# A change to a kernel

A Trainium2 kernel in raw Bass. Each change is traced through the code before it is run; then its result is given, and at the end why.

## The inputs

From the reference program:

~~~python
D_MODEL = 2048
BATCH = 1
SEQ = 256
DEPTH = 1
N_MIXERS = 2
EPS = 1e-6
ML_HEADS = 8
ML_DQK = 128
ML_DV = 256
ML_CHUNK = 64
GATE_CAP = 15.0
SW_HEADS = 32
SW_KV_HEADS = 4
SW_HEAD_DIM = 64
SW_WINDOW = 128
SW_BLOCK = 128
D_FF = 5632
CONV_WIDTH = 3
kernel_name = "hybrid_mlstm_swa_convffn_adaln"
_drawn_inputs = setup_inputs
def setup_inputs(seed: int = 0) -> dict:
    key = jax.random.key(seed)
    ks = jax.random.split(key, 24)
    D, F = D_MODEL, D_FF
    H = ML_HEADS
    ml_in = 2 * H * ML_DQK + 2 * H * ML_DV + 2 * H
    sw_in = (SW_HEADS + 2 * SW_KV_HEADS) * SW_HEAD_DIM
    def nrm(k, shape, scale):
        return jax.random.normal(k, shape, jnp.float32) * scale
    f_bias = jnp.linspace(3.0, 6.0, H, dtype=jnp.float32)
    gate_bias = jnp.concatenate([nrm(ks[4], (H,), 0.1), f_bias + nrm(ks[5], (H,), 0.1)])
    return {
        "x": nrm(ks[0], (BATCH, SEQ, D), 1.0),
        "c": nrm(ks[1], (BATCH, D), 1.0),
        "l0_w_mod": nrm(ks[2], (D, 6 * D), 0.5 * D ** -0.5),
        "l0_b_mod": nrm(ks[3], (6 * D,), 0.01),
        "l0_w_in": nrm(ks[6], (D, ml_in), D ** -0.5),
        "l0_gate_bias": gate_bias,
        "l0_h_norm": 1.0 + nrm(ks[7], (H * ML_DV,), 0.02),
        "l0_w_out": nrm(ks[8], (H * ML_DV, D), (H * ML_DV) ** -0.5),
        "l0_w_up": nrm(ks[9], (D, 2 * F), D ** -0.5),
        "l0_conv_w": nrm(ks[10], (CONV_WIDTH, 2 * F), CONV_WIDTH ** -0.5),
        "l0_conv_b": nrm(ks[11], (2 * F,), 0.01),
        "l0_w_down": nrm(ks[12], (F, D), F ** -0.5),
        "l1_w_mod": nrm(ks[13], (D, 6 * D), 0.5 * D ** -0.5),
        "l1_b_mod": nrm(ks[14], (6 * D,), 0.01),
        "l1_w_qkv": nrm(ks[15], (D, sw_in), D ** -0.5),
        "l1_q_norm": 1.0 + nrm(ks[16], (SW_HEAD_DIM,), 0.02),
        "l1_k_norm": 1.0 + nrm(ks[17], (SW_HEAD_DIM,), 0.02),
        "l1_sinks": nrm(ks[18], (SW_HEADS,), 1.0),
        "l1_w_out": nrm(ks[19], (SW_HEADS * SW_HEAD_DIM, D), (SW_HEADS * SW_HEAD_DIM) ** -0.5),
        "l1_w_up": nrm(ks[20], (D, 2 * F), D ** -0.5),
        "l1_conv_w": nrm(ks[21], (CONV_WIDTH, 2 * F), CONV_WIDTH ** -0.5),
        "l1_conv_b": nrm(ks[22], (2 * F,), 0.01),
        "l1_w_down": nrm(ks[23], (F, D), F ** -0.5),
    }
def setup_inputs(seed=0):
    import zlib
    import numpy as np
    out = dict(_drawn_inputs(seed))
    spreads = {}
    factors = {'l0_b_mod': 4.938, 'l0_h_norm': 78.974, 'l0_conv_b': 87.613}
    for name, (base, spread) in spreads.items():
        noise = np.random.default_rng([zlib.crc32(name.encode()), seed]).standard_normal(out[name].shape)
        drawn = base * np.exp(spread * noise) if base else spread * noise
        out[name] = __import__('jax').numpy.asarray(drawn.astype(out[name].dtype))
    for name, factor in factors.items():
        out[name] = (out[name] * factor).astype(out[name].dtype)
    return out
~~~

## The kernel

This version passes the check below. Parts that the changes do not touch are left out, as marked.

~~~python
import concourse.bass as bass
from concourse import mybir
from contextlib import ExitStack
def hybrid_mlstm_convffn_adaln_kernel(nc, x_d, c_d, w_mod, b_mod, w_in, gate_bias, h_norm, w_out,
                                      w_up, conv_w, conv_b, w_down, out_d):
    f32 = mybir.dt.float32
    f32r = mybir.dt.float32r
    ALU = mybir.AluOpType
    ACT = mybir.ActivationFunctionType
    ds = bass.ds
    P = 128
    SEQ, D = x_d.shape[1], x_d.shape[2]
    TB = SEQ // P
    KT = D // P
    H = gate_bias.shape[0] // 2
    DV = h_norm.shape[0] // H
    DK = (w_in.shape[1] - 2 * H * DV - 2 * H) // (2 * H)
    F = w_down.shape[0]
    FT = F // P
    COL_K, COL_V, COL_O, COL_G = H * DK, 2 * H * DK, 2 * H * DK + H * DV, 2 * H * DK + 2 * H * DV
    EPS, GATE_CAP = 1e-6, 15.0
    QUARTER = 512
    UNIT = D
    HALF = UNIT // 2
    assert (TB, KT, DK, DV, H) == (2, 16, 128, 256, 8) and FT == 44
    K_FIRST = 6
    PAIRS = (K_FIRST // 2, (KT - K_FIRST) // 2)
# ... lines 28 to 31 left out
    STRIPS = len(PASS[0])
    V_PASS1 = STRIPS * PAIRS[0]
    V_VO = V_PASS1 + 4 * PAIRS[1]
    V_OUT = V_PASS1 + STRIPS * PAIRS[1]
    STRIP_COL = {"K": COL_K, "Q": 0, "V": COL_V, "O": COL_O}
# ... lines 37 to 44 left out
    F_TILE = [0, 16, 32]
    OUT_ORDER = [(0, 0), (0, 1), (0, 2), (1, 0), (1, 1), (1, 2), (0, 3), (1, 3)] \
        + [(q, g) for q in (2, 3) for g in range(4)]
# ... lines 48 to 55 stand in the diff
    WIDE = (85, 128)
    MODS_ALONE = 2 * KT
    MOD_SLOT = [V_PASS1 + p for p in (5, 7, 8, 10, 12, 13, 15, 17, 18)] \
        + [V_VO + e for e in (0, 1, 3, 4, 6, 8, 9, 11, 13, 14, 16, 18, 19, 21, 23, 24, 26, 28, 29, 31, 33, 34,
                              36, 38)] \
        + [V_OUT + f for f in (2, 4, 5, 7, 9, 10, 12, 13, 15, 17, 19, 21, 23, 26, 28)]
# ... lines 62 to 72 left out
    GROUP = 3 * P
# ... lines 74 to 77 left out
    with ExitStack() as ctx:
        def sem(name):
            return ctx.enter_context(nc.semaphore(name))
        KB = 1024
        BASE = (nc.sbuf_base + 63) // 64 * 64
        def place(name, shape, offset, dt=f32):
            return nc.alloc_sbuf_tensor_at(name, shape, dt, offset=BASE + offset)
# ... lines 85 to 90 left out
        w_hi = place("w_hi", [P, 4, HALF], 48 * KB, f32r)
        w_lo = place("w_lo", [P, 4, HALF], 64 * KB, f32r)
        acc = place("acc", [P, 2, D], 80 * KB)
        g_bc = place("g_bc", [P, D], 96 * KB)
# ... lines 95 to 100 left out
        mod_wide = place("mod_wide", [P, 2, D], 136 * KB)
# ... lines 102 to 104 left out
        xn0 = place("xn0", [P, TB, D], 152 * KB)
        v = place("v", [P, H, TB, DV + 1], 168 * KB)
        o_lo = place("o_lo", [P, KT * SEQ], 168 * KB, f32r)
        act_lo = place("act_lo", [P, 16 * SEQ], 168 * KB, f32r)
        V_END = 168 * KB + 4 * H * TB * (DV + 1)
# ... lines 110 to 116 stand in the diff
        hn_rows = place("hn_rows", [KT, P], 96 * KB + 512)
        cv_rows = place("cv_rows", [2 * FT, 4, P], 194 * KB)
        weights = place("weights", [P, 384], 104 * KB)
# ... lines 120 to 133 left out
        y_acc = place("y_acc", [P, TB, D], 184 * KB)
        conv_gate = place("conv_gate", [P, 2, SEQ], 80 * KB)
        conv_val = place("conv_val", [P, 2, SEQ], 82 * KB)
        act_full = place("act_full", [P, 2, SEQ], 84 * KB)
        up_sum = place("up_sum", [P, 2, SEQ], 86 * KB)
# ... lines 139 to 145 stand in the diff
        c_wide = place("c_wide", [P, KT // 4 + 1, P], V_END)
        wg_raw = place("wg_raw", [P, KT, 2 * H], tail + 5 * KB)
        m_row = place("m_row", [H, SEQ], tail + 5 * KB)
        ones_row = place("ones_row", [H, SEQ], tail + 4 * KB)
        y_tmp = place("y_tmp", [P, TB, QUARTER], tail + 2 * KB)
        cT = place("cT", [P, KT], tail + 6144)
        hnT = place("hnT", [P, KT], tail + 6208)
        cvT = place("cvT", [P, 4 * 2 * FT], tail + 6272)
        scale_p = place("scale_p", [P, KT], tail + 7680)
        shift_p = place("shift_p", [P, KT], tail + 7744)
        small = place("small", [P, 14, TB], tail + 7808)
        (ss, ms, rstd, den_sq, h_ss, h_ms, minus_half) = (small[:, n, :] for n in range(7))
        gate_b, gate_b15 = small[0:G_ROWS, 11, 0:1], small[0:G_ROWS, 12, 0:1]
        h_scale = small[:, 13, :]
        ps = ctx.enter_context(nc.psum_tensor("ps", [P, 8, 512], f32))
# ... lines 161 to 178 left out
        half_done = sem("half_done")
# ... lines 180 to 186 left out
        colsum_done = sem("colsum_done")
# ... lines 188 to 191 left out
        sc_made = sem("sc_made")
        sq_made = sem("sq_made")
        ms_made = sem("ms_made")
        rstd_made = sem("rstd_made")
        xn_made = sem("xn_made")
        xT_ready = sem("xT_ready")
        xT_copied = sem("xT_copied")
        ss_summed, eps_set = sem("ss_summed"), sem("eps_set")
        raw_gated, y_gated = sem("raw_gated"), sem("y_gated")
        y_last, z_made, diag_made, rstd_row, t_made = (sem("y_last"), sem("z_made"), sem("diag_made"),
                                                       sem("rstd_row"), sem("t_made"))
# ... lines 203 to 214 left out
        rows_summed, rows_copied = sem("rows_summed"), sem("rows_copied")
# ... lines 216 to 221 left out
        exp_made, probs_made, pv_done = sem("exp_made"), sem("probs_made"), sem("pv_done")
        den_sq_made, h_ss_made, h_ms_made = sem("den_sq_made"), sem("h_ss_made"), sem("h_ms_made")
        h_scale_made = sem("h_scale_made")
# ... lines 225 to 231 stand in the diff
        out_stored = sem("out_stored")
        RAW0 = 8
# ... lines 234 to 257 left out
        def last_parts(q, t):
            return [(0, SEQ), (SEQ, QUARTER)] if (q, t) == (3, 1) else [(0, QUARTER)]
# ... lines 260 to 267 left out
        def first_sum(n, k):
            behind = n == 1 and k >= 2
            c0 = (k - 2 if behind else k) * WIDE[n]
# ... lines 271 to 444 left out
        def _(pool):
# ... lines 446 to 459 left out
            def clear_acc(n):
                nc.gpsimd.memset(acc[:, n % 2, :], 0.0).then_inc(acc_cleared, 1)
                pool.wait_ge(acc_cleared, n + 1)
                col = MOD_ORDER[n]
# ... lines 464 to 476 left out
            for n in range(4):
                for j in range(2):
                    src = wg_raw[:, 4 * n:4 * n + 4, j * H:(j + 1) * H]
                    hi = wg[:, n, j, :].rearrange("p (k h) -> p k h", h=H)
                    lo = wg[:, n, 2 + j, :].rearrange("p (k h) -> p k h", h=H)
# ... lines 482 to 490 left out
            def head(h):
                pool.wait_ge(h_ms_made, 2 * h + 2)
                wait_from_1(pool, gated_made, 2 * h)
                nc.gpsimd.tensor_tensor(h_scale, h_ms, minus_half, ALU.pow).then_inc(h_scale_made, 1)
# ... lines 495 to 522 left out
            def add_y(i):
                for t in range(TB):
                    pool.wait_ge(y_scaled, 4 + 2 * i + t + 1)
                    part = x[:, t, ds(i * QUARTER, QUARTER)]
                    nc.gpsimd.tensor_tensor(part, part, y_tmp[:, t, :], ALU.add).then_inc(x_added, 1)
# ... lines 528 to 539 stand in the diff
                        pair = F_TILE[n] + k
                        part = ds((2 * i + k) * SEQ, SEQ)
                        pool.wait_ge(silu_made, 2 * i + pair + 1)
                        pool.wait_ge(conv_done, 4 * i + 2 * pair + 2)
                        nc.gpsimd.tensor_tensor(act_full[:, k, :], conv_gate[:, k, :],
                                                conv_val[:, k, :], ALU.mult).then_inc(prod_made, 1)
                        pool.wait_ge(prod_made, 2 * i + pair + 1)
                        pool.wait_ge(act_hi_made, 2 * i + pair + 1)
                        nc.gpsimd.tensor_tensor(act_lo[:, part], act_full[:, k, :],
                                                act_hi[:, part].bitcast(f32), ALU.subtract)\
                                 .then_inc(pair_done, 1)
                if n == 1:
                    store_gate(1)
                    pool.wait_ge(y_scaled, 4 + 8)
                    spread_gate(1)
        @block.scalar
        def _(act):
            def split_hi(v, plus=0):
# ... lines 558 to 561 left out
                elif v % 2 == 0:
                    act.wait_ge(raw_in[v // 2 % 4], 16 * ((v - V_OUT) // 8 + 1) + 2 * plus)
                if v >= 2 * U_LAST:
                    act.wait_ge(raw_gated, 2 * (v - 2 * U_LAST) + 2)
                nc.scalar.activation(w_hi[:, v % 4, :], raw_half(v), ACT.Copy).then_inc(w_hi_made, 1)
            def first_hi(c):
                act.wait_ge(half_done, V_UP + c - 3)
                if c < 4:
                    act.wait_ge(raw_in[c], 16 * ((V_UP - V_OUT) // 8 + 1))
                nc.scalar.activation(w_hi[:, c % 4, :], raw_half(V_UP + FIRST_HALVES[c]), ACT.Copy)\
                         .then_inc(w_hi_made, 1)
# ... lines 573 to 580 left out
            def sums_of_squares():
                for t in range(TB):
                    nc.scalar.activation(xn0[:, t, :], x[:, t, :], ACT.Square,
                                         accum_out=ss[:, t:t + 1]).then_inc(sq_made, 1)
            def normalise(n):
                act.wait_ge(rstd_made, n + 1)
                for t in range(TB):
                    nc.scalar.activation(xn0[:, t, :], x[:, t, :], ACT.Copy,
                                         scale=rstd[:, t:t + 1]).then_inc(xn_made, 1)
            def copy_xT0():
                for g in range(KT // 2):
                    act.wait_ge(xT_ready, g + 1)
                    nc.scalar.activation(xnT[:, 2 * g:2 * g + 2, :],
                                         ps[:, 4 + g % 4, :].rearrange("p (k t) -> p k t", k=2),
                                         ACT.Copy).then_inc(xT_copied, 1)
# ... lines 596 to 609 left out
            nc.scalar.activation(cT[:], ps[:, 0, 0:KT], ACT.Copy).then_inc(params_made, 1)
            for n in range(2):
                col = MOD_ORDER[n]
# ... lines 613 to 620 left out
            nc.scalar.activation(hnT[:], ps[:, 1, 0:KT], ACT.Copy).then_inc(params_made, 1)
            copy_xT0()
            def scale_shift(n, count, src, out, plus_one):
                act.wait_ge(colsum_done, count)
                if plus_one:
                    nc.scalar.activation(out, src, ACT.Copy, bias=1.0).then_inc(sc_made, 1)
                else:
# ... lines 628 to 634 stand in the diff
            def store_strip(m):
                for b in range(2):
                    nc.scalar.activation(strip_sums(0, m)[b], bank_heads(0, m, b), ACT.Copy)\
                             .then_inc(evac0, 1)
            def seed_strip(m):
                if m == STRIPS:
                    act.wait_ge(evac0, 2 * (STRIPS - 1))
                elif m == STRIPS + 1:
# ... lines 643 to 654 left out
            def gates(e):
# ... lines 656 to 659 left out
                if e == -3:
                    act.wait_ge(g_added, 2)
                    act.wait_ge(gb_scaled, 3)
                    nc.scalar.activation(th[:], g_sum[:], ACT.Tanh, bias=gate_b15,
                                         scale=1.0 / GATE_CAP).then_inc(th_made, 1)
# ... lines 665 to 742 left out
            def attend(e):
# ... lines 744 to 751 left out
                if h is not None:
# ... lines 753 to 756 left out
                    nc.scalar.activation(weights[:, 0:SEQ], m_bc[h][:], ACT.Exp,
                                         bias=a_em[:, 0, h:h + 1], scale=-1.0).then_inc(exp_made, 1)
                    nc.scalar.activation(weights[:, SEQ:SEQ + P], m_bc[h][:, P:SEQ], ACT.Exp,
                                         bias=a_em[:, 1, h:h + 1], scale=-1.0).then_inc(exp_made, 1)
                h = head_at(e, E_PV + 1)
                if h is not None:
# ... lines 763 to 766 left out
                    for t in range(TB):
                        nc.scalar.activation(h_junk[:, t, :], ps[:, 2 + t, 0:DV], ACT.Square,
                                             scale=float(DV) ** -0.5, accum_out=h_ss[:, t:t + 1])\
                                 .then_inc(h_ss_made, 1)
                h = head_at(e, E_HT + 1)
                if h is not None:
                    act.wait_ge(hT_ready, h + 1)
                    for j in range(2):
                        nc.scalar.activation(o_hi[:, (2 * h + j) * SEQ:(2 * h + j + 1) * SEQ],
                                             ps[:, 0, j * SEQ:(j + 1) * SEQ], ACT.Copy,
                                             scale=hnT[:, 2 * h + j:2 * h + j + 1])\
# ... lines 778 to 780 left out
            for p in range(V_VO, V_OUT):
                slot_hi(p)
                if (p - V_VO) % PAIRS[1] == 0:
                    take_strip(STRIPS + 4 + (p - V_VO) // PAIRS[1] - 1)
# ... lines 785 to 790 stand in the diff
                    act.wait_ge(sq_made, TB + 2 * (q - 1) + t + 1)
                nc.scalar.activation(sq_junk[:, t * QUARTER:(t + 1) * QUARTER],
                                     x[:, t, q * QUARTER:(q + 1) * QUARTER], ACT.Square,
                                     scale=float(D) ** -0.5, accum_out=ss_quarter[:, t, q:q + 1])\
                         .then_inc(sq_made, 1)
            def take_z(q):
                act.wait_ge(xT_ready, KT // 2 + q + 1)
                if q == 2:
                    act.wait_ge(mod_done, 2 + 3 * KT)
                for j in range(4):
                    k = 4 * q + j
                    nc.scalar.activation(xnT[:, k, :],
                                         ps[:, 2 + j // 2, (j % 2) * SEQ:(j % 2 + 1) * SEQ],
# ... lines 804 to 818 stand in the diff
                attend(V_OUT + f - V_VO)
                if f == 13:
                    scale_shift(3, 6, turned(1, QUARTER, 4), scale_p[:].rearrange("p (j b) -> p j b", j=4), True)
                    act.wait_ge(sc_made, 6)
                if f == 9:
                    act.wait_ge(scores_made, H)
                    copy_rows(1, 1)
# ... lines 826 to 836 left out
                       .then_inc(cv_in, 16)
            for k in range(KT):
# ... lines 839 to 851 stand in the diff
            def take_y(n, q):
                if n:
                    act.wait_ge(y_seeded, 2 * (4 * (n - 1) + q) + 2)
                for t in range(TB):
                    nc.scalar.activation(y_acc[:, t, q * QUARTER:(q + 1) * QUARTER],
                                         ps[:, 2 * (q % 2) + t, :], ACT.Copy).then_inc(y_taken, 1)
            def seed_y(n, q):
# ... lines 859 to 861 left out
                if n == 2 and q >= 2:
                    act.wait_ge(y_scaled, 4 + 8 + 2 * (q - 2) + 2)
# ... lines 864 to 869 left out
            def take_low(r):
                act.wait_ge(half_done, V_UP + 5 + r)
# ... lines 872 to 875 left out
            def first_tap(r):
                act.wait_ge(up_made, r + 1)
                col = (FT if r % 2 else 0) + r // 2
                nc.scalar.activation((conv_val if r % 2 else conv_gate)[:, r // 2, :], up_sum[:, r % 2, :],
                                     ACT.Identity, bias=cvT[:, ds(col + 3 * 2 * FT, 1)],
                                     scale=cvT[:, ds(col + 2 * 2 * FT, 1)]).then_inc(conv_base, 1)
# ... lines 882 to 898 left out
            for n, tiles in enumerate(CHUNKS):
                with act.Fori(int(n == 0), tiles // 2) as i:
                    for r in range(4):
# ... lines 902 to 904 left out
                        col = 2 * i + (FT if r % 2 else 0) + pair
# ... lines 906 to 918 left out
                        nc.scalar.activation(dst, up_sum[:, r % 2, :], ACT.Identity,
                                             bias=cvT[:, ds(col + 3 * 2 * FT, 1)],
                                             scale=cvT[:, ds(col + 2 * 2 * FT, 1)])\
# ... lines 922 to 943 left out
        def _(dve):
# ... lines 945 to 1118 left out
            def scale_y(yq, unit_end):
                bank = 4 + 2 * (yq % 2)
                dve.wait_ge(half_done, 2 * unit_end + 2)
                dve.wait_ge(g_bc_in, 16)
                for t in range(TB):
                    dve.wait_ge(x_added, 2 * yq + t + 1)
                    nc.vector.tensor_tensor(y_tmp[:, t, :], ps[:, bank + t, :],
                                            g_bc[:, yq * QUARTER:(yq + 1) * QUARTER], ALU.mult)\
                             .then_inc(y_scaled, 1)
            last_cols = slice(3 * QUARTER, 4 * QUARTER)
            def gate_raw(v):
                if v % 2 == 0:
                    dve.wait_ge(raw_in[v // 2 % 4], 16 * ((v - V_OUT) // 8 + 1))
                half = raw_half(v)
                for j in range(2):
                    part = half[:, j * QUARTER:(j + 1) * QUARTER]
                    nc.vector.tensor_tensor(part, part, g_bc[:, last_cols], ALU.mult).then_inc(raw_gated, 1)
            def gate_y():
                dve.wait_ge(g_bc_in, 32)
                dve.wait_ge(y_taken, 2 * 8)
                for t in range(TB):
# ... lines 1140 to 1154 stand in the diff
                for t in range(TB):
                    if t == 0:
                        dve.wait_ge(half_done, 2 * (U_DOWN[2] + 3 * q + 3))
                    dve.wait_ge(x_added, 2 * (4 + q) + t + 1)
                    nc.vector.tensor_tensor(y_tmp[:, t, :], ps[:, 2 * (q % 2) + t, :], g_bc[:, part],
                                            ALU.mult).then_inc(y_scaled, 1)
                    dve.wait_ge(y_scaled, 4 + 2 * (4 + q) + t + 1)
                    nc.vector.tensor_tensor(x[:, t, part], x[:, t, part], y_tmp[:, t, :], ALU.add)\
                             .then_inc(x_added, 1)
            for f in range(31):
                if f < 29:
                    split_lo(V_OUT + f + 3)
                else:
                    first_lo(f - 29)
                attend(V_OUT + f - V_VO)
                if f in (14, 16, 24):
                    q = (14, 16, 24).index(f)
# ... lines 1172 to 1207 stand in the diff
                    normalise(k)
                if k >= 2:
                    shift_lo(k - 2)
# ... lines 1211 to 1215 left out
            def add_g2(tile, plus):
# ... lines 1217 to 1219 left out
                nc.vector.scalar_tensor_tensor(out=acc[:, 1, :], in0=mod_raw[:, 0, :],
                                               scalar=cT[:, ds(tile + plus, 1)], in1=acc[:, 1, :],
                                               op0=ALU.mult, op1=ALU.add).then_inc(mod_done, 1)
            def take_up(n, r, i):
                w, total = 2 * F_TILE[n] + r, up_sum[:, r % 2, :]
                dve.wait_ge(low_taken, 4 * i + w + 1)
                nc.vector.tensor_tensor(total, ps[:, 4 + r, 0:SEQ], total, ALU.add).then_inc(up_made, 1)
            def convolve(n, r, i):
# ... lines 1228 to 1230 left out
                col = 2 * i + (FT if r % 2 else 0) + pair
# ... lines 1232 to 1279 left out
        def _(pe):
            mm = nc.tensor.matmul
# ... lines 1282 to 1290 left out
            def up_unit(u, w, plus=0):
# ... lines 1292 to 1299 left out
                last.then_inc(half_done, 1)
# ... lines 1301 to 1305 left out
                last.then_inc(half_done, 1)
            def b_half(u, half, banks, group, groups, act_hi3, act_lo3, clear=True):
                v = 2 * u + half
                pe.wait_ge(raw_done, RAW0 + v + 1)
                for j in range(2):
                    k = 4 * group + 2 * half + j
                    first, final = k == 0 and clear, k == 4 * groups - 1
                    hi = w_hi[:, v % 4, j * QUARTER:(j + 1) * QUARTER]
                    lo = w_lo[:, v % 4, j * QUARTER:(j + 1) * QUARTER]
                    for t in range(TB):
                        out = ps[:, banks + t, :]
                        s_hi = act_hi3[:, k, t * P:(t + 1) * P]
                        s_lo = act_lo3[:, k, t * P:(t + 1) * P]
                        mm(out, s_hi, hi, start=first, stop=False, skip_group_check=True)
                        mm(out, s_hi, lo, start=False, stop=False, skip_group_check=True)
                        last = mm(out, s_lo, hi, start=False, stop=final, skip_group_check=True)
# ... lines 1322 to 1340 stand in the diff
                for part in range(3):
                    if part == 0:
                        pe.wait_ge(w_hi_made, 1)
                    if part == 1:
                        pe.wait_ge(raw_done, RAW0 + 1)
                    for k in range(2):
                        if part == 0:
                            pe.wait_ge(hm_hi_made, k + 1)
                        if part == 2:
# ... lines 1350 to 1355 left out
                last.then_inc(half_done, 1)
            def in_half(vh):
                n, m, kp = strip_of(vh)
                bank = strip_banks(m)
                first, final = (0, 2 * PAIRS[0] - 1) if n == 0 else (2 * PAIRS[0], KT - 1)
# ... lines 1361 to 1366 left out
                for i in range(2):
# ... lines 1368 to 1372 left out
                    hi = w_hi[:, vh % 4, i * QUARTER:(i + 1) * QUARTER]
                    lo = w_lo[:, vh % 4, i * QUARTER:(i + 1) * QUARTER]
# ... lines 1375 to 1388 left out
                last.then_inc(half_done, 1)
            def transpose_kq(s):
# ... lines 1391 to 1393 left out
                for i in range(4):
                    f = (H if kind == "Q" else 0) + 4 * j + i
                    for t in range(TB):
                        c0 = (i % 2) * SEQ + t * P
                        last = nc.tensor.transpose(ps[:, i // 2, c0:c0 + P], kq_rows[:, f, t, :],
                                                   ident[:])
                last.then_inc(kqT_ready, 1)
            def column_sums(n, bank, first, last_k, start=True):
# ... lines 1402 to 1412 stand in the diff
                    last = mm(ps[32 * j:32 * (j + 1), bank, 0:width], ones[:, 0:32],
                              acc[:, n % 2, c0:c0 + width], start=True, stop=True)
                return last
            def turn_rows(s, bank, width):
                pe.wait_ge(rows_copied, s + 1)
                for b in range(width // P):
                    last = nc.tensor.transpose(ps[:, bank, b * P:(b + 1) * P],
                                               sum_rows[s][:, b * P:(b + 1) * P], ident[:])
                last.then_inc(colsum_done, 1)
# ... lines 1422 to 1428 left out
            def transpose_x0():
                pe.wait_ge(xn_made, TB)
                pe.wait_ge(params_made, 2)
                for g in range(KT // 2):
# ... lines 1433 to 1439 left out
                    last.then_inc(xT_ready, 1)
            pe.wait_ge(consts_made, 4)
            pe.wait_ge(silu_c, 1)
            nc.tensor.transpose(ps[:, 0, 0:KT], c_rows[:], ident[0:KT, 0:KT]).then_inc(params_T, 1)
            pe.wait_ge(still_made, 1)
            pe.wait_ge(hn_in, 16)
            nc.tensor.transpose(ps[:, 1, 0:KT], hn_rows[:], ident[0:KT, 0:KT]).then_inc(params_T, 1)
# ... lines 1447 to 1478 left out
            def gate_sums(k0):
# ... lines 1480 to 1483 left out
                for k in range(k0, k0 + 2):
                    c0 = k // 4 * 4 * F_ROW0 + k % 4 * H
# ... lines 1486 to 1565 left out
            def transpose_quarter(q):
                pe.wait_ge(x_added, 2 + 2 * q + 2)
                if q:
                    pe.wait_ge(z_made, 4 * q)
                else:
                    pe.wait_ge(gated_made, 2 * H)
                for j in range(4):
                    k = 4 * q + j
                    for t in range(TB):
                        c0 = (j % 2) * SEQ + t * P
                        last = nc.tensor.transpose(ps[:, 2 + j // 2, c0:c0 + P],
                                                   x[:, t, k * P:(k + 1) * P], ident[:])
                last.then_inc(xT_ready, 1)
            for r in range(16):
                q, g = OUT_ORDER[r]
                if g == 0:
                    if q < 2:
                        pe.wait_ge(evac1, 2 * (STRIPS - 1 + q))
                    else:
                        pe.wait_ge(y_scaled, 4 + 2 * (q - 1))
# ... lines 1586 to 1589 left out
                for half in range(2):
                    b_half(U_OUT + r, half, 4 + 2 * (q % 2), g, 4, o_hi3, o_lo3)
                    attend(V_OUT + 2 * r + half - V_VO)
                    if 2 * r + half in (18, 21, 27):
                        transpose_quarter((18, 21, 27).index(2 * r + half))
                    if r == 4 and half == 0:
                        pe.wait_ge(mod_done, 2 + 2 * KT)
                        pe.wait_ge(probs_made, H)
                        tiled_sums(3, 1, [j * QUARTER for j in range(4)], QUARTER).then_inc(rows_summed, 1)
                    elif r == 5 and half == 0:
# ... lines 1600 to 1620 stand in the diff
                    if k == 0:
                        pe.wait_ge(hm_hi_made, KT + 1)
                        for part in range(2):
                            if part == 1:
                                pe.wait_ge(hm_made, KT + 1)
                            for r in range(2):
                                mm(ps[:, 4 + r, part * SEQ:(part + 1) * SEQ], w_hi[:, r, 0:P],
                                   hm[:, 0, part, :], start=(part == 0), stop=False,
# ... lines 1629 to 1635 left out
                    for r in range(2):
                        last = up_lo(r, c + r, k, stop=(k == KT - 1))
                        if k == k0 + KT // 2 - 1:
                            last.then_inc(half_done, 1)
            def unit_half(c, r, k0):
# ... lines 1641 to 1646 left out
                last.then_inc(half_done, 1)
            act_hi3 = act_hi[:].rearrange("p (k t) -> p k t", k=16)
            act_lo3 = act_lo[:].rearrange("p (k t) -> p k t", k=16)
# ... lines 1650 to 1656 stand in the diff
            unit_half(7, 3, KT // 2)
            pe.wait_ge(up_made, 1)
            for n, tiles in enumerate(CHUNKS):
# ... lines 1660 to 1663 left out
                for r in range(tiles):
# ... lines 1665 to 1677 left out
                    if n == 1 and r == 6:
                        pe.wait_ge(mod_done, 2 + 4 * KT)
                        pe.wait_ge(up_made, 2 * F_TILE[2])
                        tiled_sums(5, 4, [j * QUARTER for j in range(4)], QUARTER).then_inc(g_summed, 1)
# ... lines 1682 to 1700 left out
~~~

## The check

Each version is built for the chip and then run in the instruction-level simulator with its race detector on. The run must end, and the outputs must be finite and agree with the reference within bounds. A version can fail by a data race, a semaphore race, a deadlock, NaN or inf, wrong values, a read of memory that it has not written, or a refusal by the build. The simulator fills memory that was never written with NaN and refuses most reads of bytes that still belong to an earlier tile. The race detector takes semaphore waits and drains, with what follows from them, as order. Queue order serves between TensorE's matmuls and transposes, except in the row-tile case below; on another engine it does not order a compute instruction's write after an earlier compute instruction's read, whatever the distance. It also counts as data races, when nothing orders them, two engines on one PSUM bank and 32-partition quadrant, reads included; two matmuls from different row tiles of one tiling mode into one bank and quadrant; and two Pool instructions in which different Q7 cores both read or both write the same 16 partitions, the cores being counted from each operand's start partition. A wait on an engine's compute instruction covers its earlier compute instructions. Most reads of SBUF or PSUM bytes last written under another tensor's name are refused, padding included.

## Change 1, to the kernel above

~~~diff
--- before.py
+++ after.py
@@ -48,8 +48,8 @@
     U_LAST = N_UNITS - CHUNKS[2] // 4
     PAIR0 = F_TILE
     V_UP = 2 * U_UP[0]
-    SUMS_AT = (7, 11)
     FIRST_HALVES = [2 * r for r in range(4)] + [2 * r + 1 for r in range(4)]
+    LAST_BLOCKS = ((0, 0, QUARTER), (1, 0, SEQ), (1, SEQ, QUARTER))
     C_SH1, C_SC1, C_G1, C_SH2, C_SC2, C_G2 = (D * n for n in range(6))
     MOD_ORDER = [C_SC1, C_SH1, C_G1, C_SC2, C_SH2, C_G2]
     M0_COLS, M1_COLS = K_FIRST * P, (KT - K_FIRST) * P
@@ -110,7 +110,7 @@
         kq = place("kq", [P, 2 * H, SEQ], V_END)
         sq_junk = place("sq_junk", [P, TB * QUARTER], 185 * KB)
         kq_rows = kq[:].rearrange("p f (t d) -> p f t d", t=TB)
-        ss_quarter = place("ss_quarter", [P, TB, 5], 192 * KB)
+        ss_quarter = place("ss_quarter", [P, TB, 6], 192 * KB)
         rstd_diag = place("rstd_diag", [P, TB, P], 193 * KB)
         tail = V_END + 16 * KB
         c_rows = place("c_rows", [KT, P], 96 * KB)
@@ -139,7 +139,8 @@
         ident = place("ident", [P, P], tail)
         ones = place("ones", [P, P], tail + 512)
         wg = place("wg", [P, 4, 4, 4 * H], tail + 2 * KB, f32r)
-        sum_rows = [place("sc1_rows", [P, GROUP], tail + 2 * KB), place("sc2_rows", [P, QUARTER], 189 * KB)]
+        sum_rows = [place("sc1_rows", [P, GROUP], tail + 2 * KB), place("sc2_rows", [P, QUARTER], 189 * KB),
+                    place("sh2_rows", [P, QUARTER], 189 * KB)]
         g_rows = [place("g1_rows", [P, QUARTER], 116 * KB), place("g2_rows", [P, QUARTER], 32 * KB)]
         hm_first = place("hm_first", [P, 2, SEQ], tail + 2 * KB)
         still = place("still", [P, 2 * P], tail + KB)
@@ -225,7 +226,7 @@
         hT_ready, tanh_made, sig_made = sem("hT_ready"), sem("tanh_made"), sem("sig_made")
         gated_made, o_hi_made, o_made = sem("gated_made"), sem("o_hi_made"), sem("o_made")
         y_scaled = sem("y_scaled")
-        x_added = sem("x_added")
+        x_added, x_part, y_part = sem("x_added"), sem("x_part"), sem("y_part")
         conv_base, tap1_made = sem("conv_base"), sem("tap1_made")
         silu_made, act_hi_made, prod_made = sem("silu_made"), sem("act_hi_made"), sem("prod_made")
         pair_done = sem("pair_done")
@@ -528,12 +529,15 @@
             for t in range(TB):
                 pool.wait_ge(x_in[t], 32)
             nc.gpsimd.memset(ss_quarter[:, :, 4], EPS).then_inc(eps_set, 1)
+            nc.gpsimd.memset(ss_quarter[:, 0, 5:6], 0.0).then_inc(eps_set, 1)
             with pool.Fori(0, 3) as i:
                 add_y(i)
             pool.wait_ge(colsum_done, 6)
             clear_acc(5)
-            pool.wait_ge(ss_summed, 1)
-            nc.gpsimd.tensor_tensor(rstd, ms, minus_half, ALU.pow).then_inc(rstd_made, 1)
+            for t in range(TB):
+                pool.wait_ge(ss_summed, t + 1)
+                nc.gpsimd.tensor_tensor(rstd[:, t:t + 1], ms[:, t:t + 1], minus_half[:, t:t + 1], ALU.pow)\
+                         .then_inc(rstd_made, 1)
             for n, tiles in enumerate(CHUNKS):
                 with pool.Fori(0, tiles // 2) as i:
                     for k in range(2):
@@ -628,7 +632,7 @@
                     nc.scalar.activation(out, src, ACT.Copy).then_inc(sc_made, 1)
             def copy_rows(s, bank):
                 act.wait_ge(rows_summed, s + 1)
-                nc.scalar.activation(sum_rows[s][:], ps[:, bank, 0:(GROUP, QUARTER)[s]], ACT.Copy)\
+                nc.scalar.activation(sum_rows[s][:], ps[:, bank, 0:(GROUP, QUARTER, QUARTER)[s]], ACT.Copy)\
                          .then_inc(rows_copied, 1)
             def turned(bank, width, groups):
                 return ps[:, bank, :].rearrange("p (b j r) -> p j b r", j=4, r=32)[:, 0:groups, 0:width // P, 0]
@@ -785,6 +789,18 @@
                 if p - V_PASS1 in KQ_COPY:
                     copy_kqT(KQ_COPY.index(p - V_PASS1))
                 attend(p - V_VO)
+            def last_squares(n):
+                t, c0, c1 = LAST_BLOCKS[n]
+                if n == 1:
+                    act.wait_ge(x_part, 1)
+                else:
+                    act.wait_ge(x_added, 2 + 2 * 3 + t + 1)
+                act.wait_ge(sq_made, TB + 2 * 2 + t + 1)
+                col = 3 if n < 2 else 5
+                nc.scalar.activation(sq_junk[:, t * QUARTER + c0:t * QUARTER + c1],
+                                     x[:, t, 3 * QUARTER + c0:3 * QUARTER + c1], ACT.Square,
+                                     scale=float(D) ** -0.5, accum_out=ss_quarter[:, t, col:col + 1])\
+                         .then_inc(sq_made, 1)
             def squares(q, t):
                 act.wait_ge(x_added, 2 + 2 * q + t + 1)
                 if q:
@@ -804,15 +820,17 @@
                                          ACT.Copy, scale=scale_p[:, k:k + 1]).then_inc(z_made, 1)
             for f in range(33):
                 if f == 31:
-                    squares(3, 0)
+                    last_squares(0)
                 if f < 29:
                     slot_hi(V_OUT + f)
+                elif f < 32:
+                    first_hi(f - 29)
                 else:
-                    first_hi(f - 29)
-                if f == 32:
-                    squares(3, 1)
+                    last_squares(1)
+                    copy_rows(2, 1)
+                    last_squares(2)
                     take_z(3)
-                    scale_shift(4, 8, ps[:, 1, 0:SUMS_AT[1]], shift_p[:, 0:SUMS_AT[1]], False)
+                    scale_shift(4, 7, turned(7, QUARTER, 4), shift_p[:].rearrange("p (j b) -> p j b", j=4), False)
                     act.wait_ge(sc_made, 7)
                 if f == 0:
                     take_strip(2 * STRIPS - 1)
@@ -839,13 +857,13 @@
                 act.wait_ge(t_made, k + 1)
                 nc.scalar.activation(hm_hi[:, k, :], xnT[:, k, :], ACT.Identity,
                                      bias=shift_p[:, k:k + 1]).then_inc(hm_hi_made, 1)
+                if k == 4:
+                    first_hi(3)
                 if k in (8, 9):
                     first_hi(k - 4)
                 if k == 7:
-                    scale_shift(4, 9, ps[:, 7, 0:KT - SUMS_AT[1]], shift_p[:, SUMS_AT[1]:KT], False)
                     act.wait_ge(params_T, 3)
                     nc.scalar.activation(cvT[:], ps[:, 6, 0:4 * 2 * FT], ACT.Copy).then_inc(params_made, 1)
-                    act.wait_ge(sc_made, 8)
                     act.wait_ge(params_made, 3)
             first_hi(6)
             first_hi(7)
@@ -1140,15 +1158,15 @@
                     nc.vector.tensor_tensor(y_acc[:, t, last_cols], y_acc[:, t, last_cols],
                                             g_bc[:, last_cols], ALU.mult).then_inc(y_gated, 1)
             def finish_last():
-                for t in range(TB):
-                    if t == 0:
-                        dve.wait_ge(y_last, 2)
+                for n, (t, c0, c1) in enumerate(LAST_BLOCKS):
+                    if n < 2:
+                        dve.wait_ge(y_last, 3 + n)
                     else:
                         dve.wait_ge(half_done, 2 * N_UNITS)
-                    dve.wait_ge(x_added, 2 * 7 + t + 1)
-                    for c0, c1 in last_parts(3, t):
-                        part = x[:, t, 3 * QUARTER + c0:3 * QUARTER + c1]
-                        nc.vector.tensor_tensor(part, part, ps[:, 2 + t, c0:c1], ALU.add).then_inc(x_added, 1)
+                    if n < 2:
+                        dve.wait_ge(x_added, 2 * 7 + t + 1)
+                    part = x[:, t, 3 * QUARTER + c0:3 * QUARTER + c1]
+                    nc.vector.tensor_tensor(part, part, ps[:, 2 + t, c0:c1], ALU.add).then_inc(x_added, 1)
             def finish(q):
                 part = slice(q * QUARTER, (q + 1) * QUARTER)
                 dve.wait_ge(g_bc_in, 32)
@@ -1172,36 +1190,50 @@
                     scale_y(q, U_OUT + f // 2 - 1)
                 add_due_mods(V_OUT + f)
             last = slice(3 * QUARTER, 4 * QUARTER)
-            for t in range(TB):
-                if t == 0:
-                    dve.wait_ge(y_last, 1)
-                else:
-                    dve.wait_ge(half_done, V_OUT + 32)
-                dve.wait_ge(x_added, 2 * (3) + t + 1)
-                nc.vector.tensor_tensor(y_tmp[:, t, :], ps[:, 6 + t, :], g_bc[:, last], ALU.mult)\
-                         .then_inc(y_scaled, 1)
-                dve.wait_ge(y_scaled, 4 + 2 * (3) + t + 1)
-                nc.vector.tensor_tensor(x[:, t, last], x[:, t, last], y_tmp[:, t, :], ALU.add)\
-                         .then_inc(x_added, 1)
-            dve.wait_ge(eps_set, 1)
-            dve.wait_ge(sq_made, TB + 4 * TB)
-            nc.vector.reduce_sum(ms, ss_quarter[:], mybir.AxisListType.X).then_inc(ss_summed, 1)
-            dve.wait_ge(rstd_made, 2)
-            for t in range(TB):
+            def mean_square(t):
+                dve.wait_ge(sq_made, TB + 3 * TB + (1, 3)[t])
+                nc.vector.reduce_sum(ms[:, t:t + 1], ss_quarter[:, t, :], mybir.AxisListType.X)\
+                         .then_inc(ss_summed, 1)
+            def diagonal(t):
+                dve.wait_ge(rstd_made, 2 + t)
                 nc.vector.tensor_scalar(rstd_diag[:, t, :], ident[:], rstd[:, t:t + 1], None, ALU.mult)\
                          .then_inc(diag_made, 1)
+            def gate_block(n):
+                t, c0, c1 = LAST_BLOCKS[n]
+                cols = slice(3 * QUARTER + c0, 3 * QUARTER + c1)
+                return nc.vector.tensor_tensor(y_tmp[:, t, c0:c1], ps[:, 6 + t, c0:c1], g_bc[:, cols], ALU.mult)
+            def add_block(n):
+                t, c0, c1 = LAST_BLOCKS[n]
+                cols = slice(3 * QUARTER + c0, 3 * QUARTER + c1)
+                return nc.vector.tensor_tensor(x[:, t, cols], x[:, t, cols], y_tmp[:, t, c0:c1], ALU.add)
+            dve.wait_ge(y_last, 1)
+            dve.wait_ge(x_added, 2 * 3 + 1)
+            gate_block(0).then_inc(y_scaled, 1)
+            dve.wait_ge(y_scaled, 4 + 2 * 3 + 1)
+            add_block(0).then_inc(x_added, 1)
+            dve.wait_ge(y_last, 2)
+            gate_block(1).then_inc(y_part, 1)
+            dve.wait_ge(y_part, 1)
+            add_block(1).then_inc(x_part, 1)
+            dve.wait_ge(eps_set, 2)
+            mean_square(0)
+            dve.wait_ge(half_done, V_OUT + 32)
+            gate_block(2).then_inc(y_scaled, 1)
+            dve.wait_ge(y_scaled, 4 + 2 * 3 + 2)
+            add_block(2).then_inc(x_added, 1)
+            diagonal(0)
+            mean_square(1)
+            diagonal(1)
             def normalise(k):
                 dve.wait_ge(z_made, k + 1)
                 nc.vector.tensor_tensor(xnT[:, k, :], xnT[:, k, :], ps[:, 0, 0:SEQ], ALU.mult)\
                          .then_inc(t_made, 1)
             def shift_lo(k):
-                if k == SUMS_AT[1]:
-                    dve.wait_ge(sc_made, 8)
                 dve.wait_ge(hm_hi_made, KT + k + 1)
                 nc.vector.scalar_tensor_tensor(out=hm_lo[:, k, :], in0=xnT[:, k, :],
                                                scalar=shift_p[:, k:k + 1], in1=hm_hi[:, k, :].bitcast(f32),
                                                op0=ALU.add, op1=ALU.subtract).then_inc(hm_made, 1)
-            dve.wait_ge(rstd_row, 1)
+            dve.wait_ge(rstd_row, TB)
             dve.wait_ge(sc_made, 7)
             for k in range(KT + 2):
                 if k < KT:
@@ -1322,19 +1354,19 @@
                 last.then_inc(half_done, 1)
             def last_unit(u, banks, k0, act_hi3, act_lo3):
                 pe.wait_ge(raw_done, RAW0 + 2 * u + 2)
-                for t in range(TB):
-                    out = ps[:, banks + t, :]
+                for n, (t, b0, b1) in enumerate(LAST_BLOCKS):
+                    out = ps[:, banks + t, b0:b1]
                     for j in range(4):
                         v, c0 = 2 * u + j // 2, (j % 2) * QUARTER
-                        hi, lo = w_hi[:, v % 4, c0:c0 + QUARTER], w_lo[:, v % 4, c0:c0 + QUARTER]
+                        hi, lo = w_hi[:, v % 4, c0 + b0:c0 + b1], w_lo[:, v % 4, c0 + b0:c0 + b1]
                         s_hi = act_hi3[:, k0 + j, t * P:(t + 1) * P]
                         s_lo = act_lo3[:, k0 + j, t * P:(t + 1) * P]
                         mm(out, s_hi, hi, start=False, stop=False, skip_group_check=True)
                         mm(out, s_hi, lo, start=False, stop=False, skip_group_check=True)
                         last = mm(out, s_lo, hi, start=False, stop=(j == 3), skip_group_check=True)
-                        if t and j % 2:
+                        if n == 2 and j % 2:
                             last.then_inc(half_done, 1)
-                    if t == 0:
+                    if n < 2:
                         last.then_inc(y_last, 1)
             def first_in_half():
                 bank = strip_banks(0)
@@ -1402,11 +1434,6 @@
                 for k in range(first, last_k):
                     last = mm(ps[:, bank, k:k + 1], acc[:, n % 2, k * P:(k + 1) * P],
                               ones[:, 0:1], start=start, stop=True, skip_group_check=not start)
-                last.then_inc(colsum_done, 1)
-            def wide_sums(n, bank, at, first, last_k):
-                for k in range(first, last_k):
-                    last = mm(ps[:, bank, at + k - first:at + k - first + P],
-                              acc[:, n % 2, k * P:(k + 1) * P], ones[:], start=True, stop=True)
                 last.then_inc(colsum_done, 1)
             def tiled_sums(n, bank, starts, width):
                 for j, c0 in enumerate(starts):
@@ -1600,21 +1627,34 @@
                         turn_rows(1, 1, QUARTER)
             pe.wait_ge(mod_done, 2 + 3 * KT)
             pe.wait_ge(sc_made, 6)
-            wide_sums(4, 1, 0, 0, SUMS_AT[0])
-            transpose_quarter(3)
-            wide_sums(4, 1, SUMS_AT[0], *SUMS_AT)
-            pe.wait_ge(diag_made, 2)
+            tiled_sums(4, 1, [j * QUARTER for j in range(4)], QUARTER).then_inc(rows_summed, 1)
+            def transpose_last(t, first, count):
+                for j in range(first, first + count):
+                    c0 = (j % 2) * SEQ + t * P
+                    last = nc.tensor.transpose(ps[:, 2 + j // 2, c0:c0 + P],
+                                               x[:, t, (12 + j) * P:(13 + j) * P], ident[:])
+                return last
+            def spread_root(t):
+                pe.wait_ge(diag_made, t + 1)
+                mm(ps[:, 0, t * P:(t + 1) * P], ones[:], rstd_diag[:, t, :], start=True, stop=True)\
+                    .then_inc(rstd_row, 1)
+            pe.wait_ge(z_made, 12)
+            pe.wait_ge(x_added, 2 + 2 * 3 + 1)
+            transpose_last(0, 0, 4)
+            pe.wait_ge(x_part, 1)
+            transpose_last(1, 0, 2)
+            pe.wait_ge(x_added, 2 + 2 * 3 + 2)
+            transpose_last(1, 2, 2).then_inc(xT_ready, 1)
+            pe.wait_ge(y_scaled, 4 + 8)
+            turn_rows(2, 7, QUARTER)
             pe.wait_ge(o_made, 2 * H)
-            for t in range(TB):
-                last = mm(ps[:, 0, t * P:(t + 1) * P], ones[:], rstd_diag[:, t, :], start=True, stop=True)
-            last.then_inc(rstd_row, 1)
-            pe.wait_ge(y_scaled, 4 + 8)
-            wide_sums(4, 7, 0, SUMS_AT[1], KT)
+            spread_root(0)
             pe.wait_ge(cv_in, 32)
             for j in range(4):
                 last = nc.tensor.transpose(ps[:, 6, j * 2 * FT:(j + 1) * 2 * FT], cv_rows[:, j, :],
                                            ident[0:2 * FT, 0:2 * FT])
             last.then_inc(params_T, 1)
+            spread_root(1)
             def two_units(c, k0):
                 pe.wait_ge(raw_done, RAW0 + V_UP + c + 2)
                 for k in range(k0, k0 + KT // 2):
@@ -1650,7 +1690,7 @@
             two_units(0, 0)
             pe.wait_ge(params_made, 3)
             unit_half(2, 2, 0)
-            pe.wait_ge(sc_made, 8)
+            pe.wait_ge(sc_made, 7)
             unit_half(3, 3, 0)
             two_units(4, KT // 2)
             unit_half(6, 2, KT // 2)
~~~

### Trace

1. The hunks in order.
 - `SUMS_AT` goes and `LAST_BLOCKS` = (0,0,512), (1,0,256), (1,256,512) arrives.
 - `ss_quarter` grows to 6 columns (192 KB).
 - `sh2_rows` joins `sum_rows` at 189 KB.
 - Semaphores `x_part` and `y_part` are new.
 - Pool: a second memset of `ss_quarter[:, 0, 5:6]`, and the pow is split per t.
 - ACT: `copy_rows` gets a third width; `last_squares` is new; the f loop moves `first_hi(3)` to k == 4; `scale_shift(4, 7, turned(7,...))` replaces two calls.
 - DVE: `finish_last` goes by blocks; the last quarter is split into `gate_block`, `add_block`, `mean_square`, `diagonal`; waits on `rstd_row` and `sc_made` change.
 - PE: `last_unit` goes by blocks; `wide_sums` is removed; `tiled_sums(4, 1)`, `transpose_last`, `turn_rows(2, 7)` and `spread_root` replace it; one `sc_made` wait becomes 7.

2. `ss_quarter`: is every column written before its reduction? For t=0, columns 0..2 come from `squares`, 3 from block 0, 4 from the EPS memset and 5 from the zero memset. For t=1, column 3 is block 1, column 5 is block 2 and column 4 is EPS. `dve.wait_ge(eps_set, 2)` covers both memsets. The squares wait is TB+3*TB+1 = 9 for t=0 and 11 for t=1; the sq_made order is 2 initial, 6 for quarters 0..2, then 9, 10, 11. Complete. Size is 2*6*4 = 48 bytes at 192 KB, below `rstd_diag` at 193 KB.

3. Shift sums: do count and layout agree? `tiled_sums(4, 1)` writes bank 1, rows 32j to 32j+31, for all four j, and makes rows_summed 3. Bank 1's last reader, `scale_shift(3)`, is covered by `sc_made` 6. `copy_rows(2, 1)` waits for 3 and fills all 128 partitions of `sh2_rows`, 189 to 191 KB. `sc2_rows`, in the same bytes, was last read by `turn_rows(1)`, whose colsum_done 6 was awaited by ACT in `scale_shift(3, 6, ...)`. `sq_junk` ends at 189 KB. The transpose puts chunk 4j+b at column b*128+32*j, which `turned` reads as (j b). colsum_done becomes 7, as awaited. The later `y_acc` over these bytes follows ACT's wait for 7.

4. Bank 7 for `turn_rows(2, 7)`: the PE waits for `y_scaled` 12. Ten counts precede the last quarter, `gate_block(0)` makes 11 and `gate_block(2)` makes 12, behind `gate_block(1)` on the same engine. That wait covers all reads of bank 7.

5. Does `gate_block(1)` overwrite `y_tmp[:, 1, 0:256]` while Pool's `add_y(2)` still reads it? The removed code waited for `x_added` 8 at t=1; the new code waits only for 7. However, PE's `transpose_quarter(2)`, at half 27, waits for `x_added` 2+4+2 = 8, and `last_unit` for the last output unit comes later on the PE. Its y_last therefore carries Pool's eighth count to the DVE. The missing wait is closed by that chain, which also keeps DVE's ninth increment behind Pool's eighth.

6. Counts of `x_added` and `y_last`: `add_block(0)` gives 9, `add_block(1)` goes to `x_part`, `add_block(2)` gives 10. `last_squares(0)` waits for 9, block 1 for x_part 1 and block 2 for 10. The first `last_unit` makes y_last 1 and 2, the second 3 and 4; `finish_last` waits for 3+n. In each `last_unit`, half_done still rises twice, at n=2 with j=1 and j=3. `finish_last` still makes three additions. All agree.

7. PSUM banks of `last_unit`, taken with real numbers. The first call uses base bank 6, matching `ps[:, 6 + t, c0:c1]` in `gate_block`. n=0 writes bank 6, columns 0:512. n=1 writes bank 7, columns 0:256, with 12 matmuls over j = 0..3, the last of which does `last.then_inc(y_last, 1)` (value 2). n=2 writes bank 7, columns 256:512, with 12 more matmuls. The only PE wait in the function is `pe.wait_ge(raw_done, RAW0 + 2 * u + 2)`, ahead of the loop.

8. Can the DVE read bank 7 during n=2? The DVE does `dve.wait_ge(y_last, 2)` and then `gate_block(1)`, which reads `ps[:, 7, 0:256]` on all 128 partitions. Nothing makes it wait for the n=2 matmuls; `dve.wait_ge(half_done, V_OUT + 32)` comes only after it and `mean_square(0)`. Nor does the PE wait for `y_part` or `x_part` before n=2; `x_part` is awaited only later, ahead of `transpose_last(1, 0, 2)`. So the PE's writes at columns 256:512 and the DVE's read at 0:256 share bank 7 and every quadrant, with no order either way. The Trainium skill's page "PSUM — Partial Sum Buffer" says that two engines on one bank and quadrant collide even at disjoint columns. The columns do not save it.

9. Did the removed lines guard this? The old DVE loop waited for `half_done` V_OUT+32 before reading bank 7 at t=1, after every matmul of the unit. The old `finish_last` likewise waited for 2*N_UNITS before both parts of bank 3. The new one reads bank 3, columns 0:256, at y_last 4, while n=2 writes bank 3, columns 256:512. The same conflict appears a second time.

10. Remaining places. `spread_root(0)` writes bank 0 after diag_made 1 and o_made, and `spread_root(1)` comes after diag_made 2; the DVE waits for `rstd_row` TB = 2 before reading. `diagonal(0)` waits for rstd_made 2, reached after the earlier 1. `take_z(3)` waits for xT_ready KT/2+4, behind all eight transposes. `first_hi(3)` at k == 4 waits on half_done V_UP and keeps the w_hi order, but the DVE's matching `first_lo(3)` is in left-out lines, so that cycle cannot be decided. No cycle shows in the printed lines of the tail: tiled sums, copy, turn and shift run one way.

11. Weighing: the unordered pair of step 8 exists on every schedule, since no semaphore links the n=2 matmuls with `gate_block(1)`, and it comes before the uncertain `first_lo(3)` point. Sums and layouts look right, so the forecast is a data race by PSUM bank conflict, first on bank 7 and again on bank 3.

Verdict before the run: it fails with a data race (chance of passing: 4 in 100).

### Result

The version failed with a data race.

~~~text
PsumBankConflict: PSUM bank conflict (core 0): DVE READ(ps) and the earlier PE WRITE(ps) both use PSUM bank 7, partitions 0-31, and nothing orders them: the earlier instruction is PE instruction #1836 and engine DVE is only synchronized with PE instructions through #1824.
Prior Instruction I-6673 :  PE Matmult out=[dt.float32@ps_set+3840:[[4096, 128], [1, 256]]] in=[dt.float32r@w_hi_59_set+3840:[[4096, 128], [1, 256]], dt.float32r@o_lo_80_set+3968:[[4096, 128], [1, 128]]] start_tensor_calc=False stop_tensor_calc=True tile_size=(128, 128) tile_position=(0, 0)  update:S[half_done]++1
Current Instruction I-3702 : DVE TensorTensor wait:S[y_last]>=2 out=[dt.float32@y_tmp_122_set+512:[[1024, 128], [1, 256]]] in=[dt.float32@ps_set+3584:[[4096, 128], [1, 256]], dt.float32@g_bc_62_set+1536:[[2048, 128], [1, 256]]] op=AluOpType.mult  update:S[y_part]++1
~~~

## Trying a fix

Step 8 found it: `wait:S[y_last]>=2` reads bank 7 at `ps_set+3584`, while PE #1836 writes `ps_set+3840`; DVE is synchronized only through #1824, the 12 matmuls before. Bank 3 repeats it. Waiting for `half_done` keeps the blocks and adds no PE wait.

~~~diff
--- before.py
+++ after.py
@@ -1160,6 +1160,6 @@
             def finish_last():
                 for n, (t, c0, c1) in enumerate(LAST_BLOCKS):
-                    if n < 2:
-                        dve.wait_ge(y_last, 3 + n)
+                    if n == 0:
+                        dve.wait_ge(y_last, 3)
                     else:
                         dve.wait_ge(half_done, 2 * N_UNITS)
@@ -1212,5 +1212,5 @@
             dve.wait_ge(y_scaled, 4 + 2 * 3 + 1)
             add_block(0).then_inc(x_added, 1)
-            dve.wait_ge(y_last, 2)
+            dve.wait_ge(half_done, V_OUT + 32)
             gate_block(1).then_inc(y_part, 1)
             dve.wait_ge(y_part, 1)
@@ -1218,5 +1218,4 @@
             dve.wait_ge(eps_set, 2)
             mean_square(0)
-            dve.wait_ge(half_done, V_OUT + 32)
             gate_block(2).then_inc(y_scaled, 1)
             dve.wait_ge(y_scaled, 4 + 2 * 3 + 2)
~~~

Each DVE read of bank 7 or 3 now follows its unit's last matmul, while block 0 still starts from `y_last`, in another bank. All counts stay, and `last_unit` waits for nothing that the DVE makes after these waits, so no cycle arises. The main risk is the moved `first_hi(3)`: its partner `first_lo(3)` is in left-out lines and could hide a deadlock. The other printed handovers look ordered, so a pass is likely. Chance of passing: 84 in 100.

The patched version passed the check.

The pass confirms that the two changed waits order the accesses to banks 7 and 3, though no run tested the bank 3 hunk alone; the patched version was not run on a chip. The patch cures the fault. It gives up the DVE's work on block 1 beside block 2's matmuls, and `y_last` 2 and 4 are no longer awaited. `mean_square(0)` now also stands behind the unit's end and could move ahead of that wait. The risk named for `first_lo(3)` did not show.

## Why change 1 failed

The rule that decides the case is the one in the Trainium skill's page "PSUM — Partial Sum Buffer": two engines on one bank and quadrant collide even at disjoint columns. Before the change, the `half_done` waits held both DVE reads at t=1 until the unit's last matmul. By that page, if the accesses overlap, a chip raises `PSUM_COLLISION` and the read may return wrong data. Nothing kept them apart, so this could happen on a chip (not run).

The trace in hindsight. The forecast was right. Steps 7 and 8 decided it, and they hold. Step 7's base bank for the first call rests on a left-out call; the message confirms bank 7. Step 9's second conflict, on bank 3, was not reached, and the patched version removes it. Step 5 relies on where the left-out `last_unit` call stands; the patched version passes without an added wait for `x_added` 8, which bears that chain out in the simulator. Step 10 left `first_lo(3)` open. The patch leaves that area untouched and the version passes, so it is settled for the simulator, as are the shift sums of step 3.

To carry over. When a matmul output is split by columns inside one PSUM bank so that another engine can start on the first part, check that a semaphore orders the read against every later write to that bank and quadrant, by making either the reader or the writer wait, since disjoint columns give no protection.
